# A change to a kernel

A Trainium2 kernel in Tile. Each change is traced through the code before it is run; then its result is given, and at the end why.

## The inputs

From the reference program:

~~~python
D_MODEL = 1024
BATCH = 1
SEQ = 256
DEPTH = 1
GRID_W = 64
CTX_LEN = 256
NH_M = 4
DQK_M = D_MODEL // 8
DV_M = D_MODEL // 4
MLSTM_CHUNK = 128
NH_D = 8
DH_D = D_MODEL // 16
Q_BLOCK = 128
ROPE_BASE = 10000.0
N_EXPERTS = 32
TOP_K = 4
D_FF = D_MODEL
SWIGLU_LIMIT = 7.0
SWIGLU_ALPHA = 1.702
EXPERT_BLOCK = 128
NORM_EPS = 1e-6
SPLIT_SIZES = (NH_M * DQK_M, NH_M * DQK_M, NH_M * DV_M, 4 * NH_M, NH_M * DV_M,
               NH_D * 2 * DH_D, NH_D * 2 * DH_D, NH_D * 2 * DH_D, D_MODEL, D_MODEL)
IN_COLS = sum(SPLIT_SIZES)
kernel_name = 'hybrid_mlstm_diffattn_moe_dit'
_drawn_inputs = setup_inputs
def setup_inputs(seed: int = 0) -> dict:
    key = jax.random.key(seed)
    ks = jax.random.split(key, 24)
    def nrm(k, shape, scale):
        return jax.random.normal(k, shape, jnp.float32) * scale
    L = DEPTH
    gate_base = jnp.array([0.0, 3.0, 0.0, 3.0], jnp.float32)[None, :, None]
    return {
        'x': nrm(ks[0], (BATCH, SEQ, D_MODEL), 1.0),
        'c': nrm(ks[1], (BATCH, D_MODEL), 1.0),
        'ctx': nrm(ks[2], (BATCH, CTX_LEN, D_MODEL), 1.0),
        'c_ctx': nrm(ks[3], (D_MODEL,), 1.0),
        'ada_w': nrm(ks[4], (L, D_MODEL, 6 * D_MODEL), 0.5 * D_MODEL ** -0.5),
        'ada_b': nrm(ks[5], (L, 6 * D_MODEL), 0.02),
        'norm1_g': 1.0 + nrm(ks[6], (L, D_MODEL), 0.02),
        'norm2_g': 1.0 + nrm(ks[7], (L, D_MODEL), 0.02),
        'w_in': nrm(ks[8], (L, D_MODEL, IN_COLS), D_MODEL ** -0.5),
        'mlstm_gate_b': (gate_base + nrm(ks[9], (L, 4, NH_M), 0.1)).reshape(L, 4 * NH_M),
        'mlstm_norm_g': 1.0 + nrm(ks[10], (L, NH_M, DV_M), 0.02),
        'diff_lambda': nrm(ks[11], (L, 4, DH_D), 0.1),
        'diff_norm_g': 1.0 + nrm(ks[12], (L, NH_D, 2 * DH_D), 0.02),
        'w_branch_a': nrm(ks[13], (L, NH_M * DV_M, D_MODEL), (NH_M * DV_M) ** -0.5),
        'w_branch_b': nrm(ks[14], (L, NH_D * 2 * DH_D, D_MODEL), (NH_D * 2 * DH_D) ** -0.5),
        'w_out': nrm(ks[15], (L, D_MODEL, D_MODEL), D_MODEL ** -0.5),
        'router_w': nrm(ks[16], (L, D_MODEL, N_EXPERTS), D_MODEL ** -0.5),
        'router_b': nrm(ks[17], (L, N_EXPERTS), 0.01),
        'exp_w1': nrm(ks[18], (L, N_EXPERTS, D_MODEL, 2 * D_FF), D_MODEL ** -0.5),
        'exp_b1': nrm(ks[19], (L, N_EXPERTS, 2 * D_FF), 0.01),
        'exp_w2': nrm(ks[20], (L, N_EXPERTS, D_FF, D_MODEL), D_FF ** -0.5),
        'exp_b2': nrm(ks[21], (L, N_EXPERTS, D_MODEL), 0.01),
        'final_norm_g': 1.0 + nrm(ks[22], (D_MODEL,), 0.02),
    }
def setup_inputs(seed=0):
    import zlib
    import numpy as np
    out = dict(_drawn_inputs(seed))
    spreads = {}
    factors = {'norm1_g': 4.405,
     'norm2_g': 2.976,
     'mlstm_norm_g': 8.0,
     'diff_lambda': 3.401,
     'diff_norm_g': 7.324,
     'router_b': 5.248,
     'exp_b1': 8.0,
     'exp_b2': 61.249,
     'final_norm_g': 8.2}
    for name, (base, spread) in spreads.items():
        noise = np.random.default_rng([zlib.crc32(name.encode()), seed]).standard_normal(out[name].shape)
        drawn = base * np.exp(spread * noise) if base else spread * noise
        out[name] = jnp.asarray(drawn.astype(out[name].dtype))
    for name, factor in factors.items():
        out[name] = (out[name] * factor).astype(out[name].dtype)
    return out
~~~

## The kernel

This version passes the check below. Parts that the changes do not touch are left out, as marked.

~~~python
from contextlib import ExitStack
import numpy as np
import concourse.bass as bass
import concourse.tile as tile
from concourse import mybir
from concourse.bass import ds
from concourse._compat import with_exitstack
F32 = mybir.dt.float32
F32R = mybir.dt.float32r
BF16 = mybir.dt.bfloat16
I32 = mybir.dt.int32
AF = mybir.ActivationFunctionType
OP = mybir.AluOpType
AX = mybir.AxisListType
PSUM = bass.MemoryType.PSUM
DRAM = bass.MemoryType.DRAM
D = 1024
KT = D // 128
T = 256
CTX = 256
E = 32
CAP = 64
EPS = 1e-6
LAM_INIT = 0.2
NEG = -1.0e30
R1, R2, LOOK = 4, 14, 2
PER_M, PER_D = 5, 5
FAR = 4096.0
ORDER = (1, 2, 3, 12, 0, 0, 0, 0, 5, 6, 10, 7, 4, 11, 8, 9, 13, 14)
C_MQ, C_MK, C_MV, C_G, C_O, C_DQ, C_DK, C_DV, C_P8, C_P9 = (
    0, 512, 1024, 2048, 2064, 3088, 4112, 5136, 6160, 7184)
K_ID, K_TRI, K_IOTA, K_FOLD = 0, 128, 256, 320
K_N = 352
F_MF, F_MB, F_COS, F_SIN = 0, 256, 512, 768
F_N = 1024
SWAP16 = [(i + 16) % 32 for i in range(32)]
def const_blocks():
# ... lines 38 to 52 left out
    for ch in range(128):
        ang = ((row if ch % 64 < 32 else col) * inv[ch % 16]).astype(np.float32)
        f[ch, F_COS:F_COS + 256] = np.cos(ang)
        f[ch, F_SIN:F_SIN + 256] = np.sin(ang) * (-1.0 if ch % 32 < 16 else 1.0)
    return c, f
class Work:
    def __init__(self):
        self.live = []
    def add(self, gen):
        self.live.append(gen)
        return gen
    def tick(self):
        for g in list(self.live):
            if next(g, self) is self:
                self.live.remove(g)
    def finish(self, name, named):
        while name not in named or named[name] in self.live:
            self.tick()
def pipe(units, period):
    units, live, t = list(units), [], 0
    while units or live:
        if units and t % period == 0:
            live.append(units.pop(0))
        for g in list(live):
            if next(g, pipe) is pipe:
                live.remove(g)
        t += 1
        yield
@with_exitstack
def hybrid_layer(ctx: ExitStack, tc, a, out, dbg=None):
    nc = tc.nc
    mm = nc.tensor.matmul
    tr = nc.tensor.transpose
    dve, act, pool = nc.vector, nc.scalar, nc.gpsimd
    ENG = mybir.EngineType
    ctx.enter_context(tc.manual_schedule())
    def dump(name, ap):
        if dbg and name in dbg:
            nc.gpsimd.dma_start(dbg[name], ap)
    def lanes(ap):
        return ap.bitcast(F32)
    def rsqrt(y, v, t):
        dve.tensor_scalar(y.bitcast(I32), v.bitcast(I32), -0.5, 1597463007.0, op0=OP.mult, op1=OP.add)
        dve.tensor_tensor(out=t, in0=y, in1=y, op=OP.mult)
        dve.tensor_tensor(out=t, in0=t, in1=v, op=OP.mult)
        dve.scalar_tensor_tensor(t, t, -10.0 / 3.0, t, op0=OP.add, op1=OP.mult)
        dve.scalar_tensor_tensor(y, t, 5.0, y, op0=OP.add, op1=OP.mult)
        dve.tensor_tensor(out=t, in0=y, in1=y, op=OP.mult)
        dve.scalar_tensor_tensor(t, t, -27.0 / 1024.0, v, op0=OP.mult, op1=OP.mult)
        dve.scalar_tensor_tensor(y, t, 0.5625, y, op0=OP.add, op1=OP.mult)
    def rstd_of(pool_, ssq, n, shape, name):
        v = pool_.tile(shape, F32, name=name + "v", bufs=1)
        y = pool_.tile(shape, F32, name=name + "y", bufs=1)
        t = pool_.tile(shape, F32, name=name + "t", bufs=1)
        dve.tensor_scalar(v, ssq, 1.0 / n, EPS, op0=OP.mult, op1=OP.add)
        rsqrt(y, v, t)
        return y
    def bcast(dst, src, off=0, n=D):
        nc.gpsimd.dma_start(dst, bass.AP(tensor=src.tensor, offset=src.offset + off, ap=[[0, 128], [1, n]]))
    keep = ctx.enter_context(tc.tile_pool(name="keep", bufs=1))
    ring = ctx.enter_context(tc.tile_pool(name="ring", bufs=R1))
    dram = ctx.enter_context(tc.tile_pool(name="dram", bufs=1, space=DRAM))
    def piece(src_ap, k, n, pool_=None, tile_=None):
        w = tile_ if tile_ is not None else (pool_ or ring).tile([128, 2048], F32, name="w", tag="w")
        v = w[:, 0:k * n].rearrange("p (k n) -> p k n", k=k)
        nc.sync.dma_start(v, src_ap)
        return v
    fr = ExitStack()
    early = ctx.enter_context(tc.tile_pool(name="early", bufs=1))
    four = fr.enter_context(tc.tile_pool(name="four", bufs=3))
    tmp2 = fr.enter_context(tc.tile_pool(name="tmp2", bufs=6))
    big = fr.enter_context(tc.tile_pool(name="big", bufs=9))
    stg = fr.enter_context(tc.tile_pool(name="stg", bufs=3))
    sm = fr.enter_context(tc.tile_pool(name="sm", bufs=1))
    upool = fr.enter_context(tc.tile_pool(name="upool", bufs=1))
    ps_acc = ctx.enter_context(tc.tile_pool(name="ps_acc", bufs=4, space=PSUM))
    ps_s = fr.enter_context(tc.tile_pool(name="ps_s", bufs=1, space=PSUM))
    ps_p = fr.enter_context(tc.tile_pool(name="ps_p", bufs=2, space=PSUM))
    def b8(shape, name, dtype=F32):
        return big.tile(shape, dtype, name=name, tag="b8")
    def f4(shape, name):
        return four.tile(shape, F32, name=name, tag="f4")
    def t2(shape, name):
        return tmp2.tile(shape, F32, name=name, tag="t2")
    def acc():
        return ps_acc.tile([128, 512], F32, name="acc", tag="acc")
    def pp():
        return ps_p.tile([128, 512], F32, name="pp", tag="pp")
    cst = keep.tile([128, K_N], F32, name="cst")
    x1 = keep.tile([128, 2, D], F32, name="x1")
    u2 = keep.tile([128, 2, D], F32, name="u2")
    gate = keep.tile([128, 2, E], F32, name="gate")
    sel = keep.tile([128, 2, E], BF16, name="sel")
    posm = keep.tile([128, 2, E], F32, name="posm")
    cnt = keep.tile([1, 1], I32, name="cnt")
    ones = keep.tile([128, 128], F32, name="ones")
    ident = cst[:, K_ID:K_ID + 128]
    fcst = early.tile([128, F_N], F32, name="fcst", tag="ea")
    cc = sm.tile([128, KT, 2], F32, name="cc")
    nc.sync.dma_start(cc, a["cT"])
    nc.sync.dma_start(cst, a["consts"])
    nc.sync.dma_start(x1, a["x"].rearrange("(m p) d -> p m d", p=128))
    xc = b8([128, 2, D], "xc")
    nc.sync.dma_start(xc, a["ctx"].rearrange("(m p) d -> p m d", p=128))
    small = {}
    def load_small(*names):
        for n in names:
            small[n] = sm.tile(list(a[n].shape), F32, name=n)
            nc.sync.dma_start(small[n], a[n])
    load_small("ng1T", "ada_bT")
    sil = sm.tile([128, KT, 32], F32, name="sil")
    pool.memset(sil, 0.0)
    pool.memset(ones, 1.0)
    trib = sm.tile([128, 128], BF16, name="trib")
    oneb = sm.tile([128, 128], BF16, name="oneb")
    B2T = sm.tile([128, KT], F32, name="B2T")
    th = sm.tile([128, KT, 2], F32, name="th")
    act.activation(th, cc, AF.Tanh, scale=0.5)
    dve.tensor_scalar(cc, cc, 0.5, None, op0=OP.mult)
    dve.scalar_tensor_tensor(sil[:, :, 0:2], th, 1.0, cc, op0=OP.add, op1=OP.mult)
    ssq = sm.tile([128, 4], F32, name="ssq1")
    xm = [xc[:, 0], xc[:, 1], x1[:, 0], x1[:, 1]]
    for m in (2, 3, 0, 1):
        j = f4([128, D], "junk")
        if m % 2 == 0:
            act.activation(j, xm[m], AF.Square, accum_out=ssq[:, m:m + 1])
        else:
            dve.scalar_tensor_tensor(j, xm[m], 1.0, xm[m], op0=OP.mult, op1=OP.mult, accum_out=ssq[:, m:m + 1])
    rs1 = rstd_of(sm, ssq, D, [128, 4], "rs1")
    dg = [t2([128, 128], "dg") for m in range(4)]
    for m in range(4):
        dve.tensor_scalar(dg[m], ident, rs1[:, m:m + 1], None, op0=OP.mult)
    S0 = ps_s.tile([128, 2, 512], F32, name="S", tag="S")
    A1 = sm.tile([128, 2, KT], F32, name="A1")
    B1 = sm.tile([128, 2, KT], F32, name="B1")
    ng1, abT = small["ng1T"], small["ada_bT"]
    pool.tensor_scalar(abT[:, 1], abT[:, 1], 1.0, None, op0=OP.add)
    quarters = [(j, h) for j in range(4) for h in range(2)]
    aw = {}
    def ada_load(n):
        for _ in range(n):
            if quarters:
                j, h = quarters.pop(0)
                w = ring.tile([128, 2048], F32, name="w", tag="w")
                v = w.rearrange("p (k s n) -> p k s n", k=4, s=2)
                for s in range(2):
                    nc.sync.dma_start(v[:, :, s], a["ada_w"][512 * h:512 * h + 512, 1024 * s + 256 * j:1024 * s + 256 * j + 256]
                                      .rearrange("(k p) n -> p k n", p=128))
                aw[j, h] = v
    def ada_first(j):
        q = slice(128 * j, 128 * j + 128)
        for h in range(2):
            for kk in range(4):
                k = 4 * h + kk
                for g in range(4):
                    mm(S0[32 * g:32 * g + 32, 0, q], sil[:, k, :], aw[j, h][:, kk, g // 2, 128 * (g % 2):128 * (g % 2) + 128],
                       start=(k == 0), stop=(k == KT - 1))
        mod = t2([128, 128], "mod0")
        act.copy(mod, S0[:, 0, q])
        tr(S0[:, 1, q], mod, ident)
        pv = S0[:, 1, q].rearrange("p (g b s) -> p s g b", g=2, b=2)
        c = slice(2 * j, 2 * j + 2)
        over = lambda v: v[:, None, c].to_broadcast([128, 2, 2])
        dve.tensor_tensor(out=A1[:, :, c], in0=pv[:, 0:2, 1], in1=over(abT[:, 1]), op=OP.add)
        dve.tensor_tensor(out=B1[:, :, c], in0=pv[:, 0:2, 0], in1=over(abT[:, 0]), op=OP.add)
        dve.tensor_tensor(out=A1[:, :, c], in0=A1[:, :, c], in1=over(ng1), op=OP.mult)
    uh = upool.tile([128, KT, 512], F32R, name="uh")
    ul = upool.tile([128, KT, 512], F32R, name="ul")
    us, xt = {}, {}
    def xpose(k):
        xt[k] = pp()
        for m in range(4):
            mm(xt[k][:, m * 128:(m + 1) * 128], xm[m][:, k * 128:(k + 1) * 128], dg[m], start=True, stop=True)
    def u_first(k):
        us[k] = t2([128, 512], "u")
        for m, s in ((0, slice(256, 512)), (1, slice(0, 256))):
            if k % 2 == 0:
                dve.tensor_scalar(us[k][:, s], xt[k][:, s], A1[:, m, k:k + 1], B1[:, m, k:k + 1],
                                  op0=OP.mult, op1=OP.add)
            else:
                act.activation(us[k][:, s], xt[k][:, s], AF.Identity, scale=A1[:, m, k:k + 1], bias=B1[:, m, k:k + 1])
    def u_second(k):
        act.copy(uh[:, k], us[k])
        dve.tensor_tensor(out=ul[:, k], in0=us[k], in1=lanes(uh[:, k]), op=OP.subtract)
    work = Work()
    mrow = dram.tile([8, 512], F32, name="mrow")
    def ada_rest():
        adab = f4([128, 2, 512], "adab")
        for b in range(2):
            nc.sync.dma_start(adab[:, b, :], bass.AP(tensor=a["ada_b"].tensor, offset=a["ada_b"].offset + 2048 * b + 2048,
                                                     ap=[[512, 4], [0, 32], [1, 512]]))
        for b in (1, 2):
            sums = b8([128, 4, 512], "sums")
            for k in range(KT):
                w = piece(a["ada_w"][k * 128:(k + 1) * 128, 2048 * b:2048 * b + 2048].rearrange("p (k n) -> p k n", k=4),
                          4, 512)
                yield
                for g in range(4):
                    if k == 0:
                        dve.tensor_scalar(sums[:, g], w[:, g], sil[:, k, 0:1], None, op0=OP.mult)
                    else:
                        dve.scalar_tensor_tensor(sums[:, g], w[:, g], sil[:, k, 0:1], sums[:, g], op0=OP.mult, op1=OP.add)
                    if g % 2:
                        yield
            ps = pp()
            for g in range(4):
                mm(ps[32 * g:32 * g + 32], ones[:, 0:32], sums[:, g], start=True, stop=True)
            m = t2([128, 512], "mod")
            dve.tensor_tensor(out=m, in0=ps, in1=adab[:, b - 1, :], op=OP.add)
            nc.gpsimd.dma_start(mrow[4 * b - 4:4 * b], m[0:128:32])
    Gc = sm.tile([128, 4, 64], F32, name="Gc")
    enm = sm.tile([128, 2, 64], F32, name="enm")
    gG = early.tile([64, 512], F32, name="gG", tag="eb")
    gN = early.tile([64, 512], F32, name="gN", tag="ec")
    nlam = sm.tile([128, 1], F32, name="nlam")
    def lam_work():
        lamr = t2([128, 256], "lamr")
        bcast(lamr, a["lam"], n=256)
        yield
        lp = t2([128, 64], "lp")
        le = sm.tile([128, 2], F32, name="le")
        for i in range(2):
            dve.scalar_tensor_tensor(lp, lamr[:, i * 128:i * 128 + 64], 1.0, lamr[:, i * 128 + 64:i * 128 + 128],
                                     op0=OP.mult, op1=OP.mult, accum_out=le[:, i:i + 1])
        act.activation(le, le, AF.Exp)
        dve.scalar_tensor_tensor(nlam, le[:, 1:2], -LAM_INIT, le[:, 0:1], op0=OP.add, op1=OP.subtract)
    def gates_work(pg):
        gf = t2([64, 512], "gf")
        gi = t2([64, 512], "gi")
        for dst, r in ((gf, 0), (gi, 64)):
            act.copy(dst[0:32], pg[r:r + 32])
            for h in range(2):
                dve.tensor_copy(dst[32:64, h * 256:h * 256 + 256], pg[r + 32:r + 64, h * 256:h * 256 + 256][:, ::-1])
        yield
        ge = t2([64, 512], "ge")
        dve.scalar_tensor_tensor(ge, gf, -1.0, gf, op0=OP.mult, op1=OP.min)
        act.activation(ge, ge, AF.Exp)
        yield
        dve.tensor_scalar(ge, ge, 1.0, None, op0=OP.add)
        act.activation(ge, ge, AF.Ln)
        yield
        dve.scalar_tensor_tensor(gf, gf, 0.0, ge, op0=OP.min, op1=OP.subtract)
        gF = t2([64, 512], "gF")
        dve.tensor_tensor_scan(gF, gf, gf, 0.0, op0=OP.add, op1=OP.min)
        yield
        pool.tensor_tensor(out=gi, in0=gi, in1=gF, op=OP.subtract)
        yield
        gM = t2([64, 512], "gM")
        dve.tensor_tensor_scan(gM, gi, gi, 0.0, op0=OP.max, op1=OP.max)
        yield
        pool.tensor_tensor(out=gF[:, 256:512], in0=gF[:, 256:512], in1=gM[:, 256:512], op=OP.add)
        for r, rv in ((slice(0, 32), 1), (slice(32, 64), -1)):
            for h in range(2):
                pool.tensor_copy(gG[r, h * 256:h * 256 + 256], gi[r, h * 256:h * 256 + 256][:, ::rv])
            pool.tensor_scalar(gN[r, 0:256], gM[r, 256:512][:, ::rv], -1.0, None, op0=OP.mult)
            pool.tensor_copy(gN[r, 256:512], gF[r, 256:512][:, ::rv])
            yield
        for _ in range(4):
            yield
        pt = pp()
        for b in range(4):
            tr(pt[:, b * 64:b * 64 + 64], gG[:, b * 128:b * 128 + 128], ident[0:64, 0:64])
        for b in range(2):
            tr(pt[:, 256 + b * 64:256 + b * 64 + 64], gN[:, 256 + b * 128:256 + b * 128 + 128], ident[0:64, 0:64])
        dve.tensor_copy(Gc, pt[:, 0:256].rearrange("p (b r) -> p b r", b=4))
        act.activation(enm, pt[:, 256:384].rearrange("p (b r) -> p b r", b=2), AF.Exp, scale=-1.0)
    St = {}
    hm_ = []
    dd = sm.tile([128, 2, 8], F32, name="dd")
    def mlstm_unit(h, d):
        if not hm_:
            hm_.append(b8([128, 2, 4, 256], "hm"))
        hm = hm_[0]
        if d == 0:
            St[h] = ps_s.tile([128, 4, 256], F32, name="S", tag="S")
            for b in range(4):
                mm(St[h][:, b], mk[:, h, b * 128:b * 128 + 128], mq[:, h], start=True, stop=True)
        S = St[h]
        r = 32 * d + h
        pn = pp()
        mm(pn[:, 0:256], ident[0:64, r:r + 1].to_broadcast([64, 128]), gN[:, 0:256], start=True, stop=True)
        yield
        dgm = t2([128, 256], "dgm")
        fm = F_MB if d else F_MF
        dve.tensor_tensor(out=dgm, in0=pn[:, 0:256], in1=fcst[:, fm:fm + 256], op=OP.add)
        Dm = f4([128, 4, 256], "Dm")
        act.activation(Dm[:, 0], pn[:, 0:256], AF.Exp, bias=Gc[:, 0, r:r + 1])
        act.activation(Dm[:, 1], pn[:, 0:256], AF.Exp, bias=Gc[:, 1, r:r + 1])
        if d == 0:
            act.activation(Dm[:, 2, 128:256], pn[:, 128:256], AF.Exp, bias=Gc[:, 2, r:r + 1])
        else:
            act.activation(Dm[:, 3, 0:128], pn[:, 0:128], AF.Exp, bias=Gc[:, 3, r:r + 1])
        act.activation(Dm[:, 2, 0:128], dgm[:, 0:128], AF.Exp, bias=Gc[:, 2, r:r + 1])
# ... lines 346 to 349 left out
        Sf = S.rearrange("p b t -> p (b t)")
        for lo, hi in (((0, 768), (896, 1024)) if d == 0 else ((0, 640), (768, 1024))):
            dve.tensor_tensor(out=Df[:, lo:hi], in0=Df[:, lo:hi], in1=Sf[:, lo:hi], op=OP.mult)
        yield
        for tt in range(2):
# ... lines 355 to 368 left out
            if d == 0:
                act.activation(hm[:, tt, h], po[:, 0:256], AF.Copy, scale=dc)
            else:
                dve.scalar_tensor_tensor(hm[:, tt, h], po[:, 0:256], dc, hm[:, tt, h], op0=OP.mult, op1=OP.add)
                j = t2([128, 256], "junk2")
                act.activation(j, hm[:, tt, h], AF.Square, accum_out=ssm[:, tt, h:h + 1])
    ssm = sm.tile([128, 2, 4], F32, name="ssm")
    def to_chan(src, gcol, vh, vl, ks):
        for k in ks:
            p = pp()
            for tt in range(2):
                tr(p[:, tt * 128:tt * 128 + 128], src(tt, k), ident)
            act.activation(vh[:, k], p[:, 0:256], AF.Copy, scale=gcol[:, k:k + 1])
            dve.scalar_tensor_tensor(vl[:, k], p[:, 0:256], gcol[:, k:k + 1], lanes(vh[:, k]),
                                     op0=OP.mult, op1=OP.subtract)
            yield
    br = {}
    def mlstm_post():
# ... lines 387 to 395 left out
        br["al"] = b8([128, KT, 256], "al", F32R)
        yield from to_chan(lambda tt, k: hm[:, tt, k // 2, (k % 2) * 128:(k % 2) * 128 + 128], mng5,
                           br["ah"], br["al"], range(KT))
    od_ = []
    sso = sm.tile([128, 2, 8], F32, name="sso")
    def diff_unit(c, h, tt):
        if not od_:
            od_.append(b8([128, 2, 8, 128], "od"))
        od = od_[0]
        dq, dk, dv = dqs[c], dks[c], dvs[c]
        S = ps_s.tile([128, 2, 512], F32, name="S", tag="S")
        for m in range(2):
            mm(S[:, m], dq[64 * m:64 * m + 64, h, tt * 128:tt * 128 + 128], dk[64 * m:64 * m + 64, h],
               start=True, stop=True)
        yield
        mx = sm.tile([128, 8], F32, name="mx", bufs=2)
        dve.tensor_reduce(out=mx[:, 0:2], in_=S, op=OP.max, axis=AX.X)
        dve.tensor_scalar(mx[:, 0:2], mx[:, 0:2], -0.125, None, op0=OP.mult)
        P = [t2([128, 512], "P") for _ in range(2)]
        for m in (1, 0):
            act.activation(P[m], S[:, m], AF.Exp, scale=0.125, bias=mx[:, m:m + 1], accum_out=mx[:, 2 + m:3 + m])
        yield
        yield
        dve.reciprocal(mx[:, 5:6], mx[:, 3:4])
        dve.tensor_tensor(out=mx[:, 5:6], in0=mx[:, 5:6], in1=nlam, op=OP.mult)
        dve.tensor_scalar(P[1], P[1], mx[:, 5:6], None, op0=OP.mult)
        dve.reciprocal(mx[:, 4:5], mx[:, 2:3])
        dve.scalar_tensor_tensor(P[0], P[0], mx[:, 4:5], P[1], op0=OP.mult, op1=OP.add)
        yield
        yield
        yield
        pa = pp()
        for b in range(4):
            tr(pa[:, b * 128:b * 128 + 128], P[0][:, b * 128:b * 128 + 128], ident)
        aT = t2([128, 512], "aT")
        act.copy(aT, pa)
        yield
        yield
        po = pp()
        for b in range(4):
            mm(po[:, 0:128], aT[:, b * 128:b * 128 + 128], dv[:, b, h * 128:h * 128 + 128],
               start=(b == 0), stop=(b == 3))
        yield
        hh = 4 * c + h
        dve.tensor_copy(od[:, tt, hh], po[:, 0:128])
        j = t2([128, 128], "junk3")
        act.activation(j, po[:, 0:128], AF.Square, accum_out=sso[:, tt, hh:hh + 1])
    def diff_post(c):
        od = od_[0]
        rso = rstd_of(sm, sso[:, :, 4 * c:4 * c + 4], 128, [128, 2, 4], "rso%d" % c)
        yield
        dve.tensor_tensor(out=od[:, :, 4 * c:4 * c + 4], in0=od[:, :, 4 * c:4 * c + 4],
                          in1=rso[:, :, :, None].to_broadcast([128, 2, 4, 128]), op=OP.mult)
        yield
        if c == 0:
            br["bh"] = b8([128, KT, 256], "bh", F32R)
            br["bl"] = b8([128, KT, 256], "bl", F32R)
        yield from to_chan(lambda tt, k: od[:, tt, k], dng8, br["bh"], br["bl"], range(4 * c, 4 * c + 4))
    ALLT, LAT = (0, 512), (256, 512)
    w_in = a["w_in"]
    class Chunk:
        def __init__(self, src, c0, kind, toks, evac, u=None, done=None, before=None, width=512, tail=None,
                     later=None, place=None):
            self.place = place
            self.ws = {}
            self.src, self.c0, self.kind, self.toks, self.evac = src, c0, kind, toks, evac
            self.u = u or (lambda: (uh, ul))
            self.done, self.before, self.width, self.tail, self.later = done, before, width, tail, later
            self.st = {}
            self.n = (toks[1] - toks[0]) // 128 if kind == "tok" else width // 128
            self.half = kind == "chan" and toks[1] - toks[0] == 256
            self.ticks = 1 if width < 512 else self.n * (2 if toks[1] - toks[0] == 512 and kind == "chan" else
                                                         2 if kind == "tok" else 1) // 4
        def load(self, i):
            self.ws[i] = piece(self.src[i * 512:i * 512 + 512, self.c0:self.c0 + 512]
                               .rearrange("(k p) n -> p k n", p=128), 4, 512,
                               tile_=self.place(i) if self.place else None)
        def split(self, k):
            n = self.width
            if n < 512:
                if k == 0:
                    self.w = piece(self.src, KT, n)
                raw = self.w[:, k]
            else:
                if k % 4 == 0 and k // 4 not in self.ws:
                    self.load(k // 4)
                raw = self.ws[k // 4][:, k % 4]
            wh = stg.tile([128, 512], F32R, name="wh")
            wl = stg.tile([128, 512], F32R, name="wl")
            act.copy(wh[:, 0:n], raw)
            dve.tensor_tensor(out=wl[:, 0:n], in0=raw, in1=lanes(wh[:, 0:n]), op=OP.subtract)
            self.st[k] = wh, wl
        def step(self, k):
            if k == 0:
                self.ps = [acc() for _ in range(self.n // 2 if self.half else self.n)]
            vh, vl = self.u()
            wh, wl = self.st.pop(k)
            st, sp = k == 0, k == KT - 1 and self.tail is None
            t0, t1 = self.toks
            for j in range(self.n):
                if self.kind == "tok":
                    s = slice(t0 + j * 128, t0 + j * 128 + 128)
                    mm(self.ps[j], vh[:, k, s], wh, start=st, stop=False)
                    mm(self.ps[j], vh[:, k, s], wl, start=False, stop=False)
                    mm(self.ps[j], vl[:, k, s], wh, start=False, stop=sp)
                else:
                    c = slice(j * 128, j * 128 + 128)
                    if self.half:
                        o, f, g = self.ps[j // 2][:, j % 2 * 256:j % 2 * 256 + 256], st and j % 2 == 0, True
                    else:
                        o, f, g = self.ps[j], st, False
                    mm(o, wh[:, c], vh[:, k, t0:t1], start=f, stop=False, skip_group_check=g)
                    mm(o, wh[:, c], vl[:, k, t0:t1], start=False, stop=False, skip_group_check=g)
                    mm(o, wl[:, c], vh[:, k, t0:t1], start=False, stop=sp, skip_group_check=g)
            if k == KT - 1:
                if self.tail:
                    self.tail(self.ps)
                for j, p in enumerate(self.ps):
                    self.evac(j, p)
                if self.later:
                    work.add(self.later(self.ps))
                if self.done:
                    self.done()
    chunks = []
    def add(*args, **kw):
        chunks.append(Chunk(*args, **kw))
    named = {}
    def start(name, gen):
        named[name] = work.add(gen)
    def need(*names):
        def f():
            for n in names:
                work.finish(n, named)
        return f
    def two(t, k):
        return t[:, k:k + 2].rearrange("p k t -> p (k t)")
    mk = b8([128, 4, 512], "mk")
    mng5 = sm.tile([128, KT], F32, name="mng5")
    dng8 = sm.tile([128, KT], F32, name="dng8")
    def start_a():
        load_small("gate_b", "mngT", "dngT", "rw", "rb")
        nc.sync.dma_start(fcst, a["fconsts"])
        pool.tensor_copy(trib, cst[:, K_TRI:K_TRI + 128])
        pool.memset(oneb, 1.0)
        pool.tensor_scalar(mng5, small["mngT"], 0.5, None, op0=OP.mult)
        pool.tensor_scalar(dng8, small["dngT"], 1.0 - LAM_INIT, None, op0=OP.mult)
        start("ada", ada_rest())
        start("lam", lam_work())
    add(w_in, C_MK, "chan", ALLT, lambda j, p: act.copy(mk[:, j], p), done=start_a,
        place=lambda i: b8([128, 2048], "wk"))
    add(a["w_g"], 0, "chan", ALLT, lambda j, p: start("gates", gates_work(p)), width=128,
        tail=lambda ps: mm(ps[0], small["gate_b"], ones[0:1, 0:1].to_broadcast([1, 512]), start=False, stop=True))
    mv = []
    for c in range(2):
        v = b8([128, 4, 2, 258], "mv")
        mv.append(v)
        pool.memset(v[:, :, :, 256:257], 1.0)
        pool.memset(v[:, :, :, 257:258], 0.0)
        def ev_v(j, p, v=v):
            (act.copy if j % 2 else dve.tensor_copy)(v[:, j, :, 0:256], p.rearrange("p (h d) -> p h d", h=2))
        add(w_in, C_MV + 512 * c, "tok", ALLT, ev_v)
    mq = f4([128, 4, 256], "mq")
    def attention():
        yield from pipe([mlstm_unit(h, d) for h in range(4) for d in range(2)], PER_M)
        while og is None:
            yield
        start("mp", mlstm_post())
        for c in range(2):
            while c not in dvs:
                yield
            yield from pipe([diff_unit(c, h, tt) for h in range(4) for tt in range(2)], PER_D)
            start("dp%d" % c, diff_post(c))
    def start_m():
        need("ada", "gates")()
        start("attn", attention())
    add(w_in, C_MQ, "chan", LAT, lambda j, p: act.mul(two(mq, 2 * j), p, 128 ** -0.5), done=start_m)
    cosb = fcst[:, F_COS:F_COS + 256]
    sinb = fcst[:, F_SIN:F_SIN + 256]
    dks, dqs, dvs = {}, {}, {}
    def rope(x):
        n = x.shape[1]
        t = t2([128, n, 256], "rt")
        cb, sb = (v[:, None, :].to_broadcast([128, n, 256]) for v in (cosb, sinb))
        for i in range(n):
            dve.stream_shuffle(t[:, i], x[:, i], SWAP16)
        pool.tensor_tensor(out=x, in0=x, in1=cb, op=OP.mult)
        dve.tensor_tensor(out=t, in0=t, in1=sb, op=OP.mult)
        pool.tensor_tensor(out=x, in0=x, in1=t, op=OP.add)
    def rope_work(x):
        for i in range(2):
            yield
            rope(x[:, 2 * i:2 * i + 2])
    def diff_chunks(c):
        def ev_k(j, p):
            if j == 0:
                dks[c] = b8([128, 4, 512], "dk")
            (act.copy if j % 2 else dve.tensor_copy)(dks[c][:, j], p)
        add(w_in, C_DK + 512 * c, "chan", ALLT, ev_k, later=lambda ps: rope_work(dks[c][:, :, 256:512]))
        def ev_q(j, p):
            if j == 0:
                dqs[c] = f4([128, 4, 256], "dq")
            act.copy(two(dqs[c], 2 * j), p)
        add(w_in, C_DQ + 512 * c, "chan", LAT, ev_q, later=lambda ps: rope_work(dqs[c]))
        def ev_v(j, p):
            if j == 0:
                dvs[c] = b8([128, 4, 512], "dv")
            (act.copy if j % 2 else dve.tensor_copy)(dvs[c][:, j], p)
        add(w_in, C_DV + 512 * c, "tok", ALLT, ev_v)
    diff_chunks(0)
    og_ = []
    for c in range(2):
        def ev_g(j, p, c=c):
            if not og_:
                og_.append(b8([128, 2, D], "og"))
            s = slice(c * 512, c * 512 + 512)
            act.activation(og_[0][:, j, s], p, AF.Tanh, scale=0.5)
            pool.tensor_scalar(og_[0][:, j, s], og_[0][:, j, s], 1.0, None, op0=OP.add)
        def start_p():
            nonlocal og
            og = og_[0]
        add(w_in, C_O + 512 * c, "tok", LAT, ev_g, done=start_p if c else None)
    og = None
    diff_chunks(1)
    t8, t9 = [], []
    for t, c0 in ((t8, C_P8), (t9, C_P9)):
        for c in range(2):
            def ev_t(j, p, t=t, c=c):
                if not t:
                    t.append(b8([128, KT, 256], "tg"))
                act.activation(two(t[0], 4 * c + 2 * j), p, AF.Tanh, scale=0.5)
            add(w_in, c0 + 512 * c, "chan", LAT, ev_t)
    for c in range(2):
        def ev_a(j, p, c=c):
            t = two(t8[0], 4 * c + 2 * j)
            dve.scalar_tensor_tensor(t, t, 1.0, p, op0=OP.add, op1=OP.mult)
        add(a["w_a"], 512 * c, "chan", (0, 256), ev_a, u=lambda: (br["ah"], br["al"]),
            before=None if c else (lambda: load_rows()))
    b1_ = []
    def before_b():
        b1_.append(early.tile([128, 512], F32, name="b1s", tag="eb"))
        nc.sync.dma_start(b1_[0], a["b1"])
        router_const()
        for i in range(2):
            chunks[-1].load(i)
    for c in range(2):
        def ev_b(j, p, c=c):
            k = 4 * c + 2 * j
            if k == 0:
                br["yh"] = b8([128, KT, 256], "yh", F32R)
                br["yl"] = b8([128, KT, 256], "yl", F32R)
            t = two(t9[0], k)
            dve.scalar_tensor_tensor(t, t, 1.0, p, op0=OP.add, op1=OP.mult)
        def late_b(ps, c=c):
            for j in range(2):
                k = 4 * c + 2 * j
                t, yh = two(t8[0], k), two(br["yh"], k)
                pool.tensor_tensor(out=t, in0=t, in1=two(t9[0], k), op=OP.add)
                act.copy(yh, t)
                dve.tensor_tensor(out=two(br["yl"], k), in0=t, in1=lanes(yh), op=OP.subtract)
                yield
            if c:
                for i in range(2):
                    yield from scaled_columns(chunks[-1].ws[i])
        add(a["w_b"], 512 * c, "chan", (0, 256), ev_b, u=lambda: (br["bh"], br["bl"]),
            before=need("attn", "dp0", "dp1") if c == 0 else before_b, later=late_b)
    rows_ = []
    def router_const():
        p = pp()
        for k in range(KT):
            mm(p[:, 0:E], B2T[:, k:k + 1].to_broadcast([128, 128]), small["rw"][:, k], start=(k == 0), stop=False)
        mm(p[:, 0:E], ones[0:1, 0:128], small["rb"], start=False, stop=True)
        act.copy(Rc, p[:, 0:E])
    def load_rows():
        rows = upool.tile([128, 4, D], F32, name="rows", tag="uh")
        rows_.append(rows)
        for i in range(3):
            bcast(rows[:, i], mrow, i * D)
        bcast(rows[:, 3], a["ng2"])
        nc.gpsimd.dma_start(B2T, bass.AP(tensor=mrow.tensor, offset=mrow.offset + D, ap=[[1, 128], [128, KT]]))
        pool.tensor_scalar(rows[:, 0], rows[:, 0], 0.5, None, op0=OP.mult)
        pool.tensor_scalar(rows[:, 2], rows[:, 2], 1.0, None, op0=OP.add)
        pool.tensor_tensor(out=rows[:, 2], in0=rows[:, 2], in1=rows[:, 3], op=OP.mult)
    wo_ = []
    def place_o(c, i):
        if c:
            return b8([128, 2048], "wo")
        if not wo_:
            wo_.append(upool.tile([128, 2, 2048], F32, name="wo", tag="ul"))
        return wo_[0][:, i]
    ss2 = sm.tile([128, 4], F32, name="ss2")
    Rc = sm.tile([128, E], F32, name="Rc")
    def biased(bias):
        G = [acc() for _ in range(2)]
        for f in range(4):
            mm(G[f // 2][64 * (f % 2):64 * (f % 2) + 64], *bias(f), start=True, stop=False)
        return G
    def bias_of(e):
        return biased(lambda f: (ident[:, f * E + e:f * E + e + 1].to_broadcast([128, CAP]), b1_[0]))
    rs2_ = []
    u2T_, plg_ = [], []
    def router_turn(c, tt):
        if not u2T_:
            u2T_.append(upool.tile([128, 2, KT, 128], F32, name="u2T", tag="ul"))
            plg_.append([pp(), pp()])
        u2T = u2T_[0]
        p = acc()
        for k in range(4):
            tr(p[:, k * 128:k * 128 + 128], u2[:, tt, c * 512 + k * 128:c * 512 + k * 128 + 128], ident)
        act.copy(u2T[:, tt, 4 * c:4 * c + 4].rearrange("p k t -> p (k t)"), p)
    def router_part(c, tt):
        for k in range(4 * c, 4 * c + 4):
            mm(plg_[0][tt][:, 0:E], u2T_[0][:, tt, k], small["rw"][:, k], start=(k == 0), stop=(k == KT - 1))
    def scaled_columns(v):
        for k in range(4):
            yield
            pool.tensor_tensor(out=v[:, k], in0=v[:, k], in1=rows_[0][:, 0, 512:1024], op=OP.mult)
    for c in range(2):
        def late_o(ps, c=c):
            s = slice(c * 512, c * 512 + 512)
            rows = rows_[0]
            for j in range(2):
                if c == 0:
                    dve.tensor_tensor(out=ps[j], in0=ps[j], in1=rows[:, 0, s], op=OP.mult)
                    dve.tensor_tensor(out=x1[:, j, s], in0=x1[:, j, s], in1=ps[j], op=OP.add)
                else:
                    dve.tensor_tensor(out=x1[:, j, s], in0=x1[:, j, s], in1=ps[j], op=OP.add)
                if c == 0:
                    yield
# ... lines 724 to 726 left out
            for j in range(2):
                act.activation(ps[j], x1[:, j, s], AF.Square, accum_out=ss2[:, 2 * c + j:2 * c + j + 1])
            if c == 1:
                sst = sm.tile([128, 2], F32, name="sst")
# ... lines 731 to 738 left out
            for j in range(2):
                router_part(c, j)
        add(a["w_o"], 512 * c, "tok", (0, 256), lambda j, p: None, u=lambda: (br["yh"], br["yl"]),
            later=late_o, place=lambda i, c=c: place_o(c, i))
    steps = [(ch, k) for ch in chunks for k in range(KT)]
    first = chunks[0]
# ... lines 745 to 765 left out
    for i, (ch, k) in enumerate(steps):
        if i < KT - 2:
            continue
        while ahead <= min(i + LOOK, len(steps) - 1):
            steps[ahead][0].split(steps[ahead][1])
            ahead += 1
        if k == 0 and ch.before:
            ch.before()
        ch.step(k)
        for _ in range(ch.ticks):
# ... lines 776 to 782 left out
    def u2_dve(tt, hf):
        s = slice(hf * 512, hf * 512 + 512)
        dve.scalar_tensor_tensor(u2[:, tt, s], u2[:, tt, s], rs2[:, tt:tt + 1], rows[:, 1, s], op0=OP.mult, op1=OP.add)
    def u2_act(tt, hf):
        s = slice(hf * 512, hf * 512 + 512)
        act.activation(u2[:, tt, s], u2[:, tt, s], AF.Copy, scale=rs2[:, tt:tt + 1])
        pool.tensor_tensor(out=u2[:, tt, s], in0=u2[:, tt, s], in1=rows[:, 1, s], op=OP.add)
# ... lines 790 to 792 left out
    lgp = sm.tile([128, 2, E], F32, name="lgp")
# ... lines 794 to 796 left out
    def onehots(P, pcols, n):
        dve.tensor_tensor(out=P, in0=iota[:, None, None, :].to_broadcast([128, 2, n, CAP]),
                          in1=pcols[:, :, :, None].to_broadcast([128, 2, n, CAP]), op=OP.is_equal)
    P0 = keep.tile([128, 2, 2, CAP], F32, name="P0")
    top = sm.tile([128, 2, 8], F32, name="top")
    gt = sm.tile([128, 2, E], F32, name="gt")
    eq = sm.tile([128, 2, E], F32, name="eq")
    ngt = sm.tile([128, 2, 4], F32, name="ngt")
    ce = sm.tile([128, 2, E], F32, name="ce")
# ... lines 806 to 815 left out
    off = sm.tile([128, 2, E], F32, name="off", tag="ce")
# ... lines 817 to 829 left out
    def gates_of():
# ... lines 831 to 838 left out
        cmx = sm.tile([1, 8], F32, name="cmx")
# ... lines 840 to 844 left out
    tp = lambda name, bufs, **kw: ctx.enter_context(tc.tile_pool(name=name, bufs=bufs, reuse_waits="tile", **kw))
# ... lines 846 to 850 left out
    def epiece(src, k, n):
        i = nth[0] % (R1 + R2)
        nth[0] += 1
        return piece(src, k, n, tile_=slot(i))
    def slot(i):
        if ORDER[i] == 0:
            return ring.tile([128, 2048], F32, name="w", tag="w")
        return slot2(ORDER[i])
    def slot2(i):
        return ring2[i - 1].tile([128, 2048 + 16 * (3 < i < 13)], F32, name="v%d_" % i)[:, 0:2048]
    bank1 = lambda n, bufs=1: ps_m.tile([128, 512], F32, name=n, tag=n, bufs=bufs)
    g2r = early.tile([128, D], F32, name="g2r", tag="ea")
    nc.sync.dma_start(g2r, bass.AP(tensor=mrow.tensor, offset=mrow.offset + 3 * D, ap=[[0, 128], [1, D]]))
    b2s = mo.tile([E, D], F32, name="b2s", tag="b2")
    nc.gpsimd.dma_start(b2s, a["b2"])
    gT = early.tile([E, 256], F32, name="gT", tag="ec")
    def gather(P, n):
        XG = mt.tile([128, KT, n * CAP], F32, name="XG", tag="XG")
        for hf in range(2):
            p = bank1("pga", 2).rearrange("p (k s) -> p k s", k=4)
            for kk in range(4):
                k = hf * 4 + kk
                for tt in range(2):
                    mm(p[:, kk, 0:n * CAP], u2[:, tt, k * 128:k * 128 + 128],
                       P[:, tt].rearrange("p e s -> p (e s)"), start=(tt == 0), stop=(tt == 1))
            (act.copy if hf else dve.tensor_copy)(XG[:, hf * 4:hf * 4 + 4], p[:, :, 0:n * CAP])
        return XG
    def gated(P, gcols, n):
        PG = mt.tile([128, 2, n + 1, CAP], F32, name="PG", tag="PG")
        dve.tensor_tensor(out=PG[:, :, 0:n], in0=P, in1=gcols[:, :, :, None].to_broadcast([128, 2, n, CAP]),
                          op=OP.mult)
        pool.tensor_copy(PG[:, :, n], PG[:, :, 0])
        return PG
    def transposed(PG, n):
        PGT = mt.tile([128, 4, 128], F32, name="PGT", tag="PGT", bufs=2)
        p4 = bank1("ptr")
        for i in range(4):
            s = i // 2 if n == 2 else 0
            tr(p4[:, i * 128:i * 128 + 128], PG[:, i % 2, s:s + 2].rearrange("p e s -> p (e s)"), ident)
        act.copy(PGT.rearrange("p i t -> p (i t)"), p4)
        return PGT
    def expert(XG, sw, G, w1p, w2p, between):
# ... lines 893 to 897 left out
        g = mt.tile([128, 512], F32, name="eg")
        s = mt.tile([128, 512], F32, name="es")
        l = mt.tile([128, 512], F32, name="el")
# ... lines 901 to 909 left out
        aT_ = mt.tile([128, 4, 128], F32, name="eaT")
        act.copy(aT_.rearrange("p j s -> p (j s)"), pt_)
        Y = bank1("py")
# ... lines 913 to 920 left out
    def evac_y(Y2, Y, sw):
        for dh in range(2):
            r = slice(64 * (dh ^ sw), 64 * (dh ^ sw) + 64)
            dve.tensor_tensor(out=Y2[r, dh], in0=Y[r], in1=g2r[r, dh * 512:dh * 512 + 512], op=OP.mult)
    def scatter(PGT, Y2, parts):
        for dh in range(2):
            for tt in range(2):
                p = acc()
                mm(p, PGT[parts[dh], 2 * dh + tt, :], Y2[parts[dh], dh], start=True, stop=True)
                s = slice(dh * 512, dh * 512 + 512)
                dve.tensor_tensor(out=x1[:, tt, s], in0=x1[:, tt, s], in1=p, op=OP.add)
    def pair_in(pr):
        P = mt.tile([128, 2, 2, CAP], F32, name="P", tag="P")
        onehots(P, posm[:, :, 2 * pr:2 * pr + 2], 2)
        return P, gated(P, gate[:, :, 2 * pr:2 * pr + 2], 2)
    XG = gather(P0, 2)
    PG = gated(P0, gate[:, :, 0:2], 2)
    def out_bias():
# ... lines 939 to 942 left out
        for dh in range(2):
            s = slice(dh * 512, dh * 512 + 512)
            for tt in range(2):
                p = acc()
                mm(p, gT[:, tt * 128:tt * 128 + 128], b2s[:, s], start=True, stop=True)
                t = mt.tile([128, 512], F32, name="es")
# ... lines 949 to 952 left out
    for pr in range(E // 2):
        nxt = {}
        Y2 = mt.tile([128, 2, 512], F32, name="Y2")
        for sw in range(2):
            e = 2 * pr + sw
            w2c = {}
            def w1p(k):
                return epiece(a["w1"][e, k * 128:(k + 1) * 128, :].rearrange("p (k n) -> p k n", k=1), 1, 2048)[:, 0]
            def w2p(kf):
                if kf % 2 == 0:
                    w2c[0] = epiece(a["w2"][e, kf * 128:kf * 128 + 256, :].rearrange("(k p) n -> p k n", p=128),
                                    2, 1024)
                return w2c[0][:, kf % 2]
            def between():
                if sw == 0:
                    if pend:
                        scatter(*pend)
                    else:
                        out_bias()
                    if pr == 0:
# ... lines 973 to 978 left out
            Y = expert(XG, sw, G0 if e == 0 else bias_of(e), w1p, w2p, between)
            evac_y(Y2, Y, sw)
        pend = nxt["PGT0"] if pr == 0 else PGT, Y2, full
        if pr == 1:
            fng = mo.tile([128, D], F32, name="fng", tag="b2")
            nc.sync.dma_start(fng, bass.AP(tensor=a["fng"].tensor, offset=a["fng"].offset, ap=[[0, 128], [1, D]]))
        if "XG" in nxt:
            XG, PGT = nxt["XG"], nxt["PGT"]
    scatter(*pend)
    most = nc.values_load(cnt[0:1, 0:1], min_val=0, max_val=T)
    with tc.If(most > CAP):
        scr = dram.tile([E, 2, 128, 2], F32, name="scr")
# ... lines 991 to 993 left out
        with tc.For_i(0, E, 1) as e:
            pg2 = mt.tile([128, 2, 2], F32, name="pg2")
# ... lines 996 to 998 left out
            for r in range(1, T // CAP):
                dve.tensor_scalar(pg2[:, 0], pg2[:, 0], -float(CAP), None, op0=OP.add)
                P = mt.tile([128, 2, 1, CAP], F32, name="P", tag="P")
                onehots(P, pg2[:, 0, :, None], 1)
                XG = gather(P, 1)
                PGT = transposed(gated(P, pg2[:, 1, :, None], 1), 1)
                w2c = {}
                def w1p(k):
                    return piece(a["w1"][ds(e, 1), k * 128:(k + 1) * 128, :].rearrange("o p n -> p o n"),
                                 1, 2048, tile_=slot2(2 + k % 8))[:, 0]
                def w2p(kf):
                    if kf % 2 == 0:
                        w2c[0] = piece(a["w2"][ds(e, 1), kf * 128:kf * 128 + 256, :]
                                       .rearrange("o (k p) n -> p (o k) n", p=128), 2, 1024,
                                       tile_=slot2(10 + kf // 2))
                    return w2c[0][:, kf % 2]
                Y = expert(XG, 0, biased(lambda f: (ones[0:1, 0:CAP], b1e[:, f])), w1p, w2p, lambda: None)
                Y2 = mt.tile([128, 2, 512], F32, name="Y2")
                evac_y(Y2, Y, 0)
                scatter(PGT, Y2, (slice(0, 64), slice(64, 128)))
    ssf = mt.tile([128, 4], F32, name="ssf")
    for dh in range(2):
        for tt in range(2):
            s = slice(dh * 512, dh * 512 + 512)
            j = mt.tile([128, 512], F32, name="es")
            act.activation(j, x1[:, tt, s], AF.Square, accum_out=ssf[:, 2 * dh + tt:2 * dh + tt + 1])
            pool.tensor_tensor(out=x1[:, tt, s], in0=x1[:, tt, s], in1=fng[:, s], op=OP.mult)
    sft = mt.tile([128, 2], F32, name="sft")
    dve.tensor_tensor(out=sft, in0=ssf[:, 0:2], in1=ssf[:, 2:4], op=OP.add)
    rsf = rstd_of(mt, sft, D, [128, 2], "rsf")
    for tt in range(2):
        dve.tensor_scalar(x1[:, tt], x1[:, tt], rsf[:, tt:tt + 1], None, op0=OP.mult)
        nc.sync.dma_start(out[tt * 128:(tt + 1) * 128, :], x1[:, tt])
def layout(i):
    f = lambda v: np.ascontiguousarray(np.asarray(v, dtype=np.float32))
    kt = lambda v: f(np.asarray(v).reshape(KT, 128).T)
    r = {}
    r["x"] = f(i["x"]).reshape(T, D)
# ... lines 1037 to 1039 left out
    r["ada_w"] = f(i["ada_w"]).reshape(D, 6 * D)
    r["ada_b"] = f(i["ada_b"]).reshape(6 * D)
    r["ada_bT"] = f(f(i["ada_b"]).reshape(48, 128)[0:16].T).reshape(128, 2, KT)
    r["ng1T"] = kt(i["norm1_g"])
    r["ng2"] = f(i["norm2_g"]).reshape(D)
# ... lines 1045 to 1068 left out
def kernel(**inputs):
# ... lines 1070 to 1073 left out
    for name, v in layout(inputs).items():
        arrays["in_%s_dram" % name] = v
        args[name] = nc.dram_tensor("in_%s_dram" % name, v.shape, F32, kind="ExternalInput").ap()
    out = nc.dram_tensor("out_0_dram", (T, D), F32, kind="ExternalOutput").ap()
# ... lines 1078 to 1082 left out
~~~

## The check

Each version is built for the chip and then run in the instruction-level simulator with its race detector on. The run must end, and the outputs must be finite and agree with the reference within bounds. A version can fail by a data race, a semaphore race, a deadlock, NaN or inf, wrong values, a read of memory that it has not written, or a refusal by the build. The simulator fills memory that was never written with NaN and refuses most reads of bytes that still belong to an earlier tile. Tile gives a tile its slot at its first write; tiles of one tag take their slots in the order in which the code first writes them, while other ready work may be reordered; a deadlock over slots is found when the kernel is built.

## Change 1, to the kernel above

~~~diff
--- before.py
+++ after.py
@@ -237,10 +237,6 @@
     work = Work()
     mrow = dram.tile([8, 512], F32, name="mrow")
     def ada_rest():
-        adab = f4([128, 2, 512], "adab")
-        for b in range(2):
-            nc.sync.dma_start(adab[:, b, :], bass.AP(tensor=a["ada_b"].tensor, offset=a["ada_b"].offset + 2048 * b + 2048,
-                                                     ap=[[512, 4], [0, 32], [1, 512]]))
         for b in (1, 2):
             sums = b8([128, 4, 512], "sums")
             for k in range(KT):
@@ -252,13 +248,16 @@
                         dve.tensor_scalar(sums[:, g], w[:, g], sil[:, k, 0:1], None, op0=OP.mult)
                     else:
                         dve.scalar_tensor_tensor(sums[:, g], w[:, g], sil[:, k, 0:1], sums[:, g], op0=OP.mult, op1=OP.add)
-                    if g % 2:
-                        yield
+                    yield
+            m = t2([128, 512], "adab")
+            nc.sync.dma_start(m, bass.AP(tensor=a["ada_b"].tensor, offset=a["ada_b"].offset + 2048 * b,
+                                         ap=[[512, 4], [0, 32], [1, 512]]))
+            yield
+            yield
             ps = pp()
             for g in range(4):
                 mm(ps[32 * g:32 * g + 32], ones[:, 0:32], sums[:, g], start=True, stop=True)
-            m = t2([128, 512], "mod")
-            dve.tensor_tensor(out=m, in0=ps, in1=adab[:, b - 1, :], op=OP.add)
+            dve.tensor_tensor(out=m, in0=ps, in1=m, op=OP.add)
             nc.gpsimd.dma_start(mrow[4 * b - 4:4 * b], m[0:128:32])
     Gc = sm.tile([128, 4, 64], F32, name="Gc")
     enm = sm.tile([128, 2, 64], F32, name="enm")
@@ -566,7 +565,7 @@
             yield from pipe([diff_unit(c, h, tt) for h in range(4) for tt in range(2)], PER_D)
             start("dp%d" % c, diff_post(c))
     def start_m():
-        need("ada", "gates")()
+        need("gates")()
         start("attn", attention())
     add(w_in, C_MQ, "chan", LAT, lambda j, p: act.mul(two(mq, 2 * j), p, 128 ** -0.5), done=start_m)
     cosb = fcst[:, F_COS:F_COS + 256]
@@ -629,7 +628,7 @@
             t = two(t8[0], 4 * c + 2 * j)
             dve.scalar_tensor_tensor(t, t, 1.0, p, op0=OP.add, op1=OP.mult)
         add(a["w_a"], 512 * c, "chan", (0, 256), ev_a, u=lambda: (br["ah"], br["al"]),
-            before=None if c else (lambda: load_rows()))
+            before=None if c else (lambda: (need("ada")(), load_rows())))
     b1_ = []
     def before_b():
         b1_.append(early.tile([128, 512], F32, name="b1s", tag="eb"))
~~~

### Trace

1. The diff, hunk by hunk.
 - `ada_rest` loses `adab`, an `f4` tile (pool `four`, 3 slots), and its two sync DMAs.
 - The inner loop yields after every `g` instead of after every second one.
 - A `t2` tile `m` (pool `tmp2`, 6 slots, 2 KiB) receives the bias by a sync DMA. Two yields follow, then `ps = pp()` (2 PSUM slots), the four matmuls, and an add in place into `m`.
 - `start_m` needs only `"gates"`.
 - The `before` of the first `w_a` chunk now runs `need("ada")()` and then `load_rows()`.

2. Bias indices. The old `adab[:, b]` was filled from `2048 * b + 2048` for b = 0, 1 and read as `adab[:, b - 1]`, giving offsets 2048 and 4096. The new offset `2048 * b` for b = 1, 2 gives 2048 and 4096. The pattern `[[512, 4], [0, 32], [1, 512]]` names 4·32 rows of 512, matching `[128, 512]`. The values are the same.

3. Operands of `dve.tensor_tensor(out=m, in0=ps, in1=m, op=OP.add)`. There is one PSUM input and one SBUF input, and the output lies exactly on the SBUF input. The Trainium skill limits VectorE to one PSUM tensor input, which holds here. With one PSUM input there is no two-port mode that would split the stream, so an exact elementwise overlap reads each element before replacing it. The DMA into `m` is a tracked write before the add, and the DMA to `mrow` is a tracked read after it.

4. Tick numbers, counted from `start_a` (last step of chunk 0, whose `ticks` is 4·2//4 = 2). This takes the loop `for _ in range(ch.ticks)` to advance `work` once per turn; its body is left out.
 - Chunk 0 gives ticks 1-2; `w_g` (one per step) 3-10; the two `mv` chunks 11-26 and 27-42; `mq` (4·1//4 = 1) 43-50.
 - `start_m` runs before tick 50. The old generator yielded 3 times per k, 48 in all, and ended at tick 49, which agrees with the old `need`.
 - The new one yields 5 per k plus 2, or 42 per b. Tick 41 loads the first `m`, tick 43 does its matmuls and starts b = 2, tick 83 loads the second `m`, and tick 85 ends it.
 - `gates` starts before tick 10 and has 12 yields, so it ends at tick 22. `need("gates")` adds no ticks.
 - So `ada` now overlaps `attention()` from tick 50 to 85. Chunks there: `dk` 51-66, `dq` 67-74, `dv` 75-90.

5. Is `mrow` read before it is written? Its readers are `load_rows` and the later `g2r` DMA. `load_rows` comes from `before` at the first `w_a` chunk, far after tick 90, and `need("ada")()` precedes it in the tuple. `work.finish` ticks until the generator has left `live`, so the `nc.gpsimd.dma_start(mrow[...])` calls have been written into the program first. `mrow` is a pool tile, so the RAW wait comes from Tile. `need`, `named` and `start` exist by then. Closed by `before=None if c else (lambda: (need("ada")(), load_rows()))`.

6. What else went with the removed wait in `start_m`? It had kept `ada` ahead of attention in the written order, so no engine's queue could interleave the two there. `nlam` comes from `lam`, which ends on its second tick. `Gc`, `enm` and `gN` come from `gates`, still waited for. Nothing in the printed lines of `mlstm_unit` or `diff_unit` reads `mrow` or `sums`.

7. `b8`, nine slots. `mv` are first written by memset when the chunks are built, then `wk` tiles and `mk`, then `sums` at tick 2, `sums` at tick 44, `hm` after tick 50, `dk` at about tick 65, `dv` at about 89. The order of first writes matches the old one: the second `sums` precedes `hm` in both. Does its longer life exhaust the pool? At tick 66 the live ones are `mk`, two `mv`, `sums`, `hm`, `dk`: six. At `dv` the second `sums` is already past its last reader at tick 85. Six of nine leaves room.

8. `f4`, three slots. Users after the change are `junk`, `mq`, `Dm`, `dq`. `adab` was gone by attention in the old order and is absent now, so pressure only drops. `f4` stays at 4 KiB because of `junk`, and `t2` stays at 2 KiB, so no space grows.

9. `t2`, six slots. One way to a deadlock is later `t2` tiles whose DVE or other writes precede the add of `m` in queue order while waiting for `m`'s slot.
 - First `m`, ticks 41-43: `gates` ended at 22 and `mv` and `mq` evacuations use no `t2`. No competitor.
 - Second `m`, ticks 83-85: rope of `dq` starts at tick 74 and allocates at 75 and 76, so it has ended. Units of the pipe start every 5 ticks from tick 50; unit 6 starts at 80 and unit 7 at 85. A unit allocates one `dgm`, and `junk2` for `d == 1`; some lines of the unit are left out. The diff units with their `P`, `aT` and `junk3` wait for the mlstm pipe and for `og`, both past tick 85. The visible demand in two ticks stays well under five extra slots.

10. `pp`, two slots, is the tighter place. If both slots held tiles whose DVE readers come after ada's add, PE would wait for a slot, DVE would wait in the add for PE, and the reader would be stuck behind it.
 - `pn` of a unit is written in one tick and read by `dve.tensor_tensor(out=dgm, in0=pn...)` in the next, so it is held over a yield.
 - At tick 43 attention has not begun and the `gates` transposes are read; both slots are free.
 - At tick 85, `work.tick` takes generators in list order, and `ada` was added before `attn`. Unit 7 issues its `pn` in tick 85 after ada's turn; unit 6's `pn` was read at tick 81. No `pn` is held when `ps` is requested.
 - A `po` may be held over a yield, but the lines of `mlstm_unit` that would show this are left out. Even one held `po` leaves a slot. Two at once is not shown, and the left-out part decides it.
 - Inside ada, `ps` is written and read with no yield between.

11. `ring`, four slots. An ada piece is loaded, then used over the next four ticks. In `dq`, one step per tick, five ticks load at most two chunk pieces; in `dk` and `dv` at most one or two. A chunk piece is split over four steps, during which ada loads at most two. Four newer `w` tiles never precede the last use of an older one, so no ring wait crosses engine order.

12. Queue neighbours. The added sync DMA into `m` waits for a `t2` slot ahead of later `w` loads. Its earlier holders are short-lived, and their readers do not need those later loads in the printed lines. `sums` and `ones` remain live through tick 85, and `sil` through tick 82, with `sil` and `ones` in single-buffer pools.

13. Weighing. Values and offsets are equal, and the order of `mrow` is kept by the moved `need`. The riskiest new access is `ps = pp()` at tick 85 among the mlstm units. It is met by `ada` preceding `attn` in the list and by the last `pn` having been read at tick 81; the remaining doubt is `po` in the left-out lines, where a slot cycle would be a deadlock. The forecast is a pass.

Verdict before the run: it passes the check (chance of passing: 85 in 100).

### Result

The version passed the check.

## Why change 1 passed

A near version deadlocked:

~~~text
DeadlockException: Deadlock detected!
Tile dq_1662 (needed by I-1663, InstTensorCopy from kernel.py::596) is waiting for a slot of tag 'f4' of pool 'four' (bufs=3); all of that tag's slots are held by Dm_1602, adab_601, mq_177.
Tile w_1889 (needed by I-1890, InstDMACopy from kernel.py::118) is waiting for a slot of tag 'w' (without tag= or offset=, a tile's tag is its name) of pool 'ring' (bufs=4); all of that tag's slots are held by w_1592, w_1625, w_1708, w_1748.
[cut]
~~~

From that version to this one:

~~~diff
--- before.py
+++ after.py
@@ -238,8 +238,4 @@
     mrow = dram.tile([8, 512], F32, name="mrow")
     def ada_rest():
-        adab = f4([128, 2, 512], "adab")
-        for b in range(2):
-            nc.sync.dma_start(adab[:, b, :], bass.AP(tensor=a["ada_b"].tensor, offset=a["ada_b"].offset + 2048 * b + 2048,
-                                                     ap=[[512, 4], [0, 32], [1, 512]]))
         for b in (1, 2):
             sums = b8([128, 4, 512], "sums")
@@ -254,9 +250,13 @@
                         dve.scalar_tensor_tensor(sums[:, g], w[:, g], sil[:, k, 0:1], sums[:, g], op0=OP.mult, op1=OP.add)
                     yield
+            m = t2([128, 512], "adab")
+            nc.sync.dma_start(m, bass.AP(tensor=a["ada_b"].tensor, offset=a["ada_b"].offset + 2048 * b,
+                                         ap=[[512, 4], [0, 32], [1, 512]]))
+            yield
+            yield
             ps = pp()
             for g in range(4):
                 mm(ps[32 * g:32 * g + 32], ones[:, 0:32], sums[:, g], start=True, stop=True)
-            m = t2([128, 512], "mod")
-            dve.tensor_tensor(out=m, in0=ps, in1=adab[:, b - 1, :], op=OP.add)
+            dve.tensor_tensor(out=m, in0=ps, in1=m, op=OP.add)
             nc.gpsimd.dma_start(mrow[4 * b - 4:4 * b], m[0:128:32])
     Gc = sm.tile([128, 4, 64], F32, name="Gc")
~~~

The place most likely to break is tag `f4` (3 slots). With `need("gates")()` the generator `ada_rest` runs on into attention and finishes around tick 85, while `dq` is first written just before tick 74. The code keeps this right by no longer taking `adab` from `f4`: the bias goes into `m = t2([128, 512], "adab")`, loaded only after all of one b's sums. Then `f4` carries only `mq`, `Dm` and `dq` there, and three slots suffice.

The near version kept `adab = f4([128, 2, 512], "adab")`, read by the add of b = 2. By its yields (5 per k, 40 per b) that add comes at about tick 81. The message shows the result: `dq_1662` waits while `Dm_1602, adab_601, mq_177` hold all three slots. Its second line, `w_1889` waiting for `ring`, suggests how it closes: the copy into `dq` blocks later splits, `w` slots stay held, ada's later loads and so its last read of `adab` cannot come. That chain, and what keeps `Dm_1602` held, is likely only, since the message is cut.

In the kernel before the change, `need("ada", "gates")()` ended the reads of `adab` before any `Dm`. The message names only the holders; that a slot stays held until its tile's last access is how Tile releases tiles.

The trace in hindsight. Step 8 decided it: it lists `f4` as `junk`, `mq`, `Dm`, `dq` and notes that `adab` is absent. It did not say that the overlap found in step 4 makes that absence necessary, and step 13 names `ps = pp()` as the riskiest access instead. The recounts agree: 48 old yields, 42 per b now, ticks 43 and 85, `gates` ending at 22, `dq` at 67-74.

Steps 9 and 10 rest on left-out lines of `mlstm_unit`; step 9 also leaves out that `junk2` stands in `for tt in range(2)`, so two per unit. The pass settles the doubts over `pp`, `t2` and `ring` slots for the build, nothing about the chip.

To carry over. When a wait is removed so that a background generator overlaps later work, list every tile it holds to its end and count that tag's slots against the later tiles that first write in the overlap.
